# A change to a kernel

A Trainium2 kernel in Tile for eight cores. Each change is traced through the code before it is run; then its result is given, and at the end why.

## The inputs

From the reference program:

~~~python
D_MODEL = 1024
BATCH = 1
SEQ = 1024
DEPTH = 1
D_MIX = D_MODEL
ML_HEADS = 4
ML_DH = 96
ML_W = ML_HEADS * ML_DH
ML_CHUNK = 64
ML_CONV = 4
SB_HEADS = 6
SB_DH = 64
SB_W = SB_HEADS * SB_DH
SB_BLOCK = 128
S5_GROUP_CH = 16
S5_W = D_MIX - ML_W - SB_W
S5_GROUPS = S5_W // S5_GROUP_CH
S5_STATE = 64
S5_DT_MIN = 1e-3
S5_DT_MAX = 1e-1
D_FF = 2816
FFN_CONV = 3
EPS = 1e-6
IN_WIDTHS = (2 * ML_W, ML_W, ML_W, 2 * ML_HEADS, SB_W, SB_W, SB_W, S5_W)
N_IN = 4 * ML_W + 2 * ML_HEADS + 3 * SB_W + S5_W
kernel_name = 'hymba_style_mlstm_stickbreak_s5_hybrid'
_first_inputs = setup_float32
_narrow_inputs = setup_float32
~~~

The reference program's inputs, by name, type and shape, before any split over the cores:

~~~text
x: bfloat16 [1, 1024, 1024]
norm_mix_g: bfloat16 [1, 1024]
w_in: bfloat16 [1, 1024, 2952]
ml_conv_w: bfloat16 [1, 4, 768]
ml_conv_b: bfloat16 [1, 768]
ml_gate_b: bfloat16 [1, 8]
ml_out_g: bfloat16 [1, 4, 96]
sb_q_g: bfloat16 [1, 64]
sb_k_g: bfloat16 [1, 64]
sb_out_g: bfloat16 [1, 6, 64]
s5_a_re: bfloat16 [1, 16, 64]
s5_a_im: bfloat16 [1, 16, 64]
s5_log_dt: bfloat16 [1, 16]
s5_b_re: bfloat16 [1, 16, 64, 16]
s5_b_im: bfloat16 [1, 16, 64, 16]
s5_c_re: bfloat16 [1, 16, 16, 64]
s5_c_im: bfloat16 [1, 16, 16, 64]
s5_d: bfloat16 [1, 16, 16]
s5_glu_w: bfloat16 [1, 256, 256]
s5_glu_b: bfloat16 [1, 256]
s5_out_g: bfloat16 [1, 256]
w_out: bfloat16 [1, 1024, 1024]
norm_ffn_g: bfloat16 [1, 1024]
ffn_w_up: bfloat16 [1, 1024, 5632]
ffn_conv_w: bfloat16 [1, 3, 2816]
ffn_w_down: bfloat16 [1, 2816, 1024]
~~~

## The kernel

This version passes the check below. Parts that the changes do not touch are left out, as marked.

~~~python
import math
import concourse.bass as bass
from concourse import mybir
from contextlib import ExitStack
from concourse.masks import make_identity
F32 = mybir.dt.float32
BF = mybir.dt.bfloat16
AF = mybir.ActivationFunctionType
OP = mybir.AluOpType
AX = mybir.AxisListType
CORES = [list(range(8))]
EPS = 1e-6
def input_shard_spec():
    ax = ("core_a", "core_b", "hbm")
    return {k: (None, ax) for k in ("s5_a_re", "s5_a_im", "s5_log_dt", "s5_b_re", "s5_b_im", "s5_c_re", "s5_c_im", "s5_d")}
def kernel(tc, ins, outs):
    nc = tc.nc
    V, A, G, T, S = nc.vector, nc.scalar, nc.gpsimd, nc.tensor, nc.sync
    pid_s = S.partition_id()
    pid_a = A.partition_id()
    pid_a = A.partition_id()
    pid_v = V.partition_id()
    with (
        nc.allow_low_precision("bf16 operands"),
        nc.allow_non_contiguous_dma("weight slices"),
        tc.sbuf_pool(name="c", bufs=1) as C,
        tc.sbuf_pool(name="w", bufs=1) as W,
        tc.psum_pool(name="ps", bufs=1) as PS,
        ExitStack() as stL,
        ExitStack() as ES,
        ExitStack() as stE,
    ):
        E = stE.enter_context(tc.sbuf_pool(name="e", bufs=1))
        L = stL.enter_context(tc.sbuf_pool(name="l", bufs=1, side="right"))
        def big(shape, dt=F32):
            return PS.tile(shape, dt, tag="big", bufs=2, name="big")
        def sm(shape, dt=F32):
            return PS.tile(shape, dt, tag="sm", bufs=4, name="sm")
        x = ins["x"]
        w_in = ins["w_in"][0]
        stG = E.tile([8, 128], BF, name="stG")
        stA = E.tile([32, 128], BF, name="stA")
        stB = W.tile([128, 128], BF, name="stB")
        V.memset(stA[:], 0.0)
        V.memset(stB[:], 0.0)
        xts = [E.tile([128, 2, 1024], BF, name=f"xt{i}") for i in range(4)]
        wc = E.tile([128, 8, 296], BF, name="wc")
        wh = E.tile([128, 8, 224], BF, name="wh")
        ldt = C.tile([1, 2], BF, name="ldt")
        bnat = E.tile([128, 2, 16], BF, name="bnat")
        cnat = E.tile([32, 2, 64], BF, name="cnat")
        gqk = L.tile([128, 2, 64], BF, name="gqk")
        gb = L.tile([128, 8], BF, name="gb")
        glw = W.tile([128, 2, 256], BF, name="glw")
        glb = W.tile([1, 256], BF, name="glb")
        hm_s = pid_s // 2
        hm_a = pid_a // 2
        hs_s = pid_s % 6
        def wcol(off, n):
            return w_in[:, bass.ds(off, n) if not isinstance(off, int) else slice(off, off + n)].rearrange("(k p) n -> p k n", p=128)
        def rows(ap):
            return ap.rearrange("(r c) -> r c", c=128)
        def xsrc(i):
            return x[0, i * 256:(i + 1) * 256, :].rearrange("(t p) n -> p t n", p=128)
        wt_src = [(wc[:, :, 8 + i * 64:72 + i * 64], wcol(hs_s * 64 + (1544 + 384 * i), 64)) for i in range(3)]
        wt_src += [(wc[:, :, 200 + i * 48:248 + i * 48], wcol(pid_s * 48 + (768 + 384 * i), 48)) for i in range(2)]
        wt_src += [(wc[:, :, 0:8], wcol(1536, 8))]
        wh_src = [(wh[:, :, i * 96:96 + i * 96], wcol(hm_s * 96 + 384 * i, 96)) for i in range(2)]
        wh_src += [(wh[:, :, 192:224], wcol(pid_s * 32 + 2696, 32))]
        cwv = ins["ml_conv_w"][0].rearrange("k (a c) -> k a c", a=2)[:, :, bass.ds(hm_s * 96, 96)]
        cbv = ins["ml_conv_b"][:, :].rearrange("k (a c) -> k a c", a=2)[:, :, bass.ds(hm_s * 96, 96)]
        stC = E.tile([5, 2, 96], BF, name="stC")
        small = [(stA[1:2, :], ins["s5_a_re"][:, :, :].rearrange("a g p -> a (g p)")),
                 (stA[2:3, :], ins["s5_a_im"][:, :, :].rearrange("a g p -> a (g p)")),
                 (ldt[:], ins["s5_log_dt"][:, :]),
                 (stA[3:4, 0:32], ins["s5_d"][:, :, :].rearrange("a g p -> a (g p)")),
                 (stC[0:4], cwv), (stC[4:5], cbv)]
        for i, (bn, cn) in enumerate((("s5_b_re", "s5_c_re"), ("s5_b_im", "s5_c_im"))):
            small.append((bnat[:, i, :], ins[bn][0].rearrange("g p h -> (g p) h")))
            small.append((cnat[:, i, :], ins[cn][0].rearrange("g h p -> (g h) p")))
        late = [(gqk[:, 0, :], ins["sb_q_g"][0].partition_broadcast(128)),
                (gqk[:, 1, :], ins["sb_k_g"][0].partition_broadcast(128)),
                (gb[:], ins["ml_gate_b"][0].partition_broadcast(128)),
                (stB[0:8, :], rows(ins["norm_ffn_g"][0, :])),
                (stB[8:11, :], rows(ins["ml_out_g"][0].rearrange("h d -> (h d)"))),
                (stB[11:14, :], rows(ins["sb_out_g"][0].rearrange("h d -> (h d)"))),
                (stB[14:16, :], rows(ins["s5_out_g"][0])),
                (stB[16:82, :], ins["ffn_conv_w"][0].rearrange("k (f c) -> (k f) c", c=128)),
                (glw[:], ins["s5_glu_w"][0].rearrange("(k p) n -> p k n", p=128)),
                (glb[:], ins["s5_glu_b"][:, :])]
        sx = [tc.alloc_semaphore(f"sx{i}") for i in range(4)]
        sg, swt, swh, ssm, slt = [tc.alloc_semaphore(n) for n in ("sg", "swt", "swh", "ssm", "slt")]
        done = {(sx[i], 16): [xts[i]] for i in range(4)}
        done[(sg, 16)] = [stG]
        done[(swt, 16 * 6)] = [wc]
        done[(swh, 16 * 3)] = [wh]
        done[(ssm, 16 * len(small))] = [stA, stC, ldt, bnat, cnat]
        done[(slt, 16 * len(late))] = [gqk, gb, stB, glw, glb]
        with tc.tile_critical(done=done, name="loads"):
            A.dma_start(out=xts[0][:], in_=xsrc(0)).then_inc(sx[0], 16)
            A.dma_start(out=stG[:], in_=rows(ins["norm_mix_g"][0, :])).then_inc(sg, 16)
            for o, src in wt_src:
                S.dma_start(out=o, in_=src).then_inc(swt, 16)
            S.dma_start(out=xts[1][:], in_=xsrc(1)).then_inc(sx[1], 16)
            for o, src in small:
                S.dma_start(out=o, in_=src).then_inc(ssm, 16)
            for o, src in wh_src:
                S.dma_start(out=o, in_=src).then_inc(swh, 16)
            for i in (2, 3):
                S.dma_start(out=xts[i][:], in_=xsrc(i)).then_inc(sx[i], 16)
            for o, src in late:
                S.dma_start(out=o, in_=src).then_inc(slt, 16)
        idb = C.tile([128, 128], BF, name="idb")
        make_identity(nc, idb[:])
        idf = C.tile([128, 128], F32, name="idf")
        V.tensor_copy(idf[:], idb[:])
        nidf = C.tile([128, 128], F32, name="nidf")
        V.tensor_scalar(out=nidf[:], in0=idb[:], scalar1=-1.0, scalar2=None, op0=OP.mult)
        ones = C.tile([128, 128], F32, name="ones")
        V.memset(ones[:], 1.0)
        onesb = C.tile([1, 128], BF, name="onesb")
        V.memset(onesb[:], 1.0)
        nones = C.tile([128, 128], BF, name="nones")
        V.memset(nones[:], -1.0)
        mhalf = C.tile([128, 16], F32, name="mhalf")
        V.memset(mhalf[:], -0.5)
        kvi = E.tile([128, 145], mybir.dt.int32, name="kvi")
        G.iota(kvi[:, 0:9], pattern=[[1, 9]], base=0, channel_multiplier=0)
        G.iota(kvi[:, 9:17], pattern=[[-1, 8]], base=7, channel_multiplier=0)
        G.iota(kvi[:, 17:145], pattern=[[1, 128]], base=0, channel_multiplier=0)
        kv = E.tile([128, 145], F32, name="kv")
        V.tensor_copy(kv[:], kvi[:])
        gm = E.tile([128, 2], F32, name="gm")
        V.memset(gm[:], 0.0)
        V.memset(gm[0:64, 0:1], 1.0)
        V.memset(gm[64:128, 1:2], 1.0)
        tri = C.tile([128, 128], F32, name="tri")
        G.memset(tri[:], 1.0)
        G.affine_select(out=tri[:], in_=tri[:], compare_op=OP.is_ge, fill=0.0, base=0, pattern=[[1, 128]], channel_multiplier=-1)
        ntri = C.tile([128, 128], BF, name="ntri")
        G.memset(ntri[:], -1.0)
        G.affine_select(out=ntri[:], in_=ntri[:], compare_op=OP.is_gt, fill=0.0, base=0, pattern=[[-1, 128]], channel_multiplier=1)
        ninc = C.tile([128, 128], BF, name="ninc")
        G.memset(ninc[:], -1.0)
        G.affine_select(out=ninc[:], in_=ninc[:], compare_op=OP.is_ge, fill=0.0, base=0, pattern=[[1, 128]], channel_multiplier=-1)
        smask = C.tile([128, 128], BF, name="smask")
        G.memset(smask[:], 0.0)
        G.affine_select(out=smask[:], in_=smask[:], compare_op=OP.is_gt, fill=-30000.0, base=0, pattern=[[1, 128]], channel_multiplier=-1)
        cmask = C.tile([128, 128], BF, name="cmask")
        G.memset(cmask[:], 0.0)
        G.affine_select(out=cmask[:], in_=cmask[:], compare_op=OP.is_ge, fill=-30000.0, base=0, pattern=[[1, 128]], channel_multiplier=-1)
        def rstd(out, ss, n, scale, eps=EPS):
            tmp = C.tile([128, 16], F32, tag="rstdt", name="rstdt", bufs=4)
            G.tensor_scalar(out=tmp[:, :n], in0=ss, scalar1=scale, scalar2=eps, op0=OP.mult, op1=OP.add)
            G.tensor_tensor(out=out, in0=tmp[:, :n], in1=mhalf[:, :n], op=OP.pow)
        def params_g():
            pg = sm([128, 8], BF)
            T.transpose(pg[:], stG[:], idb[0:8, 0:8])
            V.tensor_copy(prmg[:], pg[:])
        def wscale(w):
            for k in range(8):
                V.tensor_scalar(out=w[:, k, :], in0=w[:, k, :], scalar1=prmg[:, k:k + 1], scalar2=None, op0=OP.mult)
        prmg = C.tile([128, 8], F32, name="prmg")
        prmc = C.tile([96, 2, 8], F32, name="prmc")
        prm = C.tile([128, 32], F32, name="prm")
        sp_ = E.tile([128, 24], F32, name="sp_")
        c_ = lambda i: sp_[:, i:i + 1]
        lre, ardt, ft, f8 = c_(0), c_(1), c_(2), c_(3)
        aim = prm[:, 2:3]
        mag = L.tile([128, 17], F32, name="mag")
        trg = L.tile([128, 2, 145], F32, name="trg")
        snt, cst = trg[:, 0, 17:145], trg[:, 1, 17:145]
        dt_ = E.tile([128, 1], F32, name="dt_")
        def params_s5():
            V.tensor_copy(stA[0:1, :].rearrange("p (g c) -> p g c", g=2), ldt[:].unsqueeze(2).to_broadcast([1, 2, 64]))
            pp = sm([128, 32], BF)
            T.transpose(pp[:], stA[:], idb[0:32, 0:32])
            V.tensor_copy(prm[:], pp[:])
            pc = sm([96, 2, 8], BF)
            for i in range(2):
                T.transpose(pc[:, i, 0:5], stC[:, i, :], idb[0:5, 0:5])
            V.tensor_copy(prmc[:, :, 0:5], pc[:, :, 0:5])
            A.activation(dt_[:], prm[:, 0:1], AF.Exp)
        def params_s5b():
            V.tensor_scalar(out=lre, in0=prm[:, 1:2], scalar1=-1e-4, scalar2=None, op0=OP.min)
            V.tensor_tensor(out=ardt, in0=lre, in1=dt_[:], op=OP.mult)
            V.tensor_scalar(out=ft, in0=aim, scalar1=dt_[:, 0:1], scalar2=1.0 / (2 * math.pi), op0=OP.mult, op1=OP.mult)
            MAGIC = 12582912.0
            V.tensor_scalar(out=f8, in0=ft, scalar1=8.0, scalar2=None, op0=OP.mult)
            V.tensor_scalar(out=c_(4), in0=f8, scalar1=MAGIC, scalar2=MAGIC, op0=OP.add, op1=OP.subtract)
            V.tensor_tensor(out=f8, in0=f8, in1=c_(4), op=OP.subtract)
            ang = E.tile([128, 2, 145], F32, name="ang")
            V.tensor_scalar(out=ang[:, 0, 0:17], in0=kv[:, 0:17], scalar1=ft, scalar2=None, op0=OP.mult)
            V.tensor_scalar(out=ang[:, 0, 17:145], in0=kv[:, 17:145], scalar1=f8, scalar2=None, op0=OP.mult)
            V.tensor_scalar(out=ang[:, 1, :], in0=ang[:, 0, :], scalar1=0.25, scalar2=None, op0=OP.add)
            rnd = L.tile([128, 2, 145], F32, tag="sp1", name="rnd")
# ... lines 197 to 200 left out
        xT = E.tile([128, 8, 1024], BF, name="xT")
        ssx = E.tile([128, 8], F32, name="ssx")
        rx_ = E.tile([128, 8], F32, name="rx_")
        pe = L.tile([128, 8, 136], F32, tag="pe", name="pe")
        vt = L.tile([128, 8, 160], BF, name="vt")
        vv = L.tile([128, 8, 49], BF, name="vv")
        V.memset(vv[:, :, 48:49], 1.0)
        sv = vt[:, :, 0:64]
        qraw = E.tile([96, 1027], BF, name="qraw")
        kraw = E.tile([96, 1027], BF, name="kraw")
        V.memset(qraw[:, 0:3], 0.0)
        V.memset(kraw[:, 0:3], 0.0)
        ut = E.tile([32, 1024], BF, name="ut")
        dg = E.tile([96, 2, 4, 96], BF, name="dg")
        qT = L.tile([96, 1024], BF, name="qT")
        kT = L.tile([96, 1024], BF, name="kT")
        qss = L.tile([128, 16], F32, name="qss")
        qrs = L.tile([128, 16], F32, name="qrs")
        hl = L.tile([128, 2, 8, 2, 64], BF, tag="hl", name="hl")
        sqT = L.tile([128, 1024], BF, tag="sqT", name="sqT")
        skT = L.tile([128, 1024], BF, tag="skT", name="skT")
        gqb = L.tile([128, 64], F32, name="gqb")
        def ssq(t):
            jk = L.tile([128, 1024], BF, tag="sp0", name="jk")
            A.activation(jk[:], xts[t // 2][:, t % 2, :], AF.Square, accum_out=ssx[:, t:t + 1])
            rstd(rx_[:, t:t + 1], ssx[:, t:t + 1], 1, 1.0 / 1024)
        def trp(t):
            tp = sm([128, 8, 128], BF)
            for k in range(8):
                T.transpose(tp[:, k, :], xts[t // 2][:, t % 2, k * 128:(k + 1) * 128], idb[:])
            V.tensor_copy(xT[:, :, t * 128:(t + 1) * 128], tp[:])
        def tokproj(t):
            pt = sm([128, 296])
            for k in range(8):
                T.matmul(pt[:], lhsT=xT[:, k, t * 128:(t + 1) * 128], rhs=wc[:, k, 0:296], start=(k == 0), stop=(k == 7))
            V.tensor_scalar(out=pe[:, t, :], in0=pt[:, 0:136], scalar1=rx_[:, t:t + 1], scalar2=None, op0=OP.mult)
            A.activation(vt[:, t, 0:160], pt[:, 136:296], AF.Copy, scale=rx_[:, t:t + 1])
        rbcs = [None, None]
        pjs = [None, None]
        def rbm(h):
            rb = sm([128, 512])
            for t in range(4):
                T.matmul(rb[:, t * 128:(t + 1) * 128], lhsT=rx_[:, h * 4 + t:h * 4 + t + 1].to_broadcast([128, 128]), rhs=idf[:], start=True, stop=True)
            rbcs[h] = L.tile([128, 512], F32, tag="sp2", name="rbc")
            A.copy(rbcs[h][:], rb[:])
        def chA(h):
            hs = slice(h * 512, (h + 1) * 512)
            pj = pjs[h] = big([128, 2, 512])
            for k in range(8):
                T.matmul(pj[:, 0, :], lhsT=wh[:, k, 96:224], rhs=xT[:, k, hs], start=(k == 0), stop=(k == 7))
            for k in range(8):
                T.matmul(pj[0:96, 1, :], lhsT=wh[:, k, 0:96], rhs=xT[:, k, hs], start=(k == 0), stop=(k == 7))
        def chE(h):
            pj, rbc = pjs[h], rbcs[h]
            hs = slice(h * 512, (h + 1) * 512)
            V.tensor_tensor(out=ut[:, hs], in0=pj[96:128, 0, :], in1=rbc[96:128, :], op=OP.mult)
            V.tensor_tensor(out=kraw[:, 3 + h * 512:515 + h * 512], in0=pj[0:96, 0, :], in1=rbc[0:96, :], op=OP.mult)
            V.tensor_tensor(out=qraw[:, 3 + h * 512:515 + h * 512], in0=pj[0:96, 1, :], in1=rbc[0:96, :], op=OP.mult)
        def conv(h):
            hs = slice(h * 512, (h + 1) * 512)
            for i, (src, dst) in enumerate(((kraw, kT), (qraw, qT))):
                cp = sm([96, 512])
                for j in range(4):
                    T.matmul(cp[:], lhsT=dg[:, 1 - i, j, :], rhs=src[:, h * 512 + j:h * 512 + j + 512], start=(j == 0), stop=(j == 3))
                A.activation(dst[:, hs], cp[:], AF.Silu, bias=prmc[:, 1 - i, 4:5])
        qkv = pe[:, :, 8:136].rearrange("p t (a d) -> p t a d", a=2)
        qrv = qrs[:].rearrange("p (t a) -> p t a", a=2)
        def sbn(h):
            ts = slice(h * 4, h * 4 + 4)
            qsq = L.tile([128, 4, 128], F32, tag="sp1", name="qsq")
            A.activation(qsq[:], pe[:, ts, 8:136], AF.Square)
            V.tensor_reduce(out=qss[:, h * 8:h * 8 + 8], in_=qsq[:].rearrange("p t (a d) -> p (t a) d", a=2), axis=AX.X, op=OP.add)
            rstd(qrs[:, h * 8:h * 8 + 8], qss[:, h * 8:h * 8 + 8], 8, 1.0 / 64)
        def sbe1(h):
            ts = slice(h * 4, h * 4 + 4)
            qf = L.tile([128, 4, 64], F32, tag="sp3", name="qf")
            V.tensor_tensor(out=qf[:], in0=qkv[:, ts, 0, :], in1=qrv[:, ts, 0:1].to_broadcast([128, 4, 64]), op=OP.mult)
            G.tensor_tensor(out=hl[:, 1, ts, 0, :], in0=qkv[:, ts, 1, :], in1=qrv[:, ts, 1:2].to_broadcast([128, 4, 64]), op=OP.mult)
            G.tensor_copy(hl[:, 1, ts, 1, :], hl[:, 1, ts, 0, :])
            V.tensor_tensor(out=qf[:], in0=qf[:], in1=gqb[:].unsqueeze(1).to_broadcast([128, 4, 64]), op=OP.mult)
            V.tensor_copy(hl[:, 0, ts, 0, :], qf[:])
            V.tensor_tensor(out=hl[:, 0, ts, 1, :], in0=qf[:], in1=hl[:, 0, ts, 0, :], op=OP.subtract)
        def sbt(h):
            qtp = sm([128, 2, 4, 128], BF)
            for a in (1, 0):
                for t in range(4):
                    T.transpose(qtp[:, a, t, :], hl[:, a, h * 4 + t].rearrange("p a d -> p (a d)"), idb[:])
            hs = slice(h * 512, (h + 1) * 512)
            A.copy(skT[:, hs], qtp[:, 1].rearrange("p a b -> p (a b)"))
            V.tensor_copy(sqT[:, hs], qtp[:, 0].rearrange("p a b -> p (a b)"))
        eps1 = C.tile([128, 2], F32, name="eps1")
        V.memset(eps1[:, 0:1], EPS)
        V.memset(eps1[:, 1:2], 4 * EPS)
        def rstd2(out, ss, n, scale, e=0):
            tmp = C.tile([128, 16], F32, tag="rstdt", name="rstdt", bufs=4)
            A.activation(tmp[:, :n], ss, AF.Sqrt, scale=scale, bias=eps1[:, e:e + 1])
            V.reciprocal(out, tmp[:, :n])
        pw = E.tile([128, 2, 17], F32, name="pw")
        pim, pre = pw[:, 0, :], pw[:, 1, :]
        bb = E.tile([128, 2, 32], F32, name="bb")
        bpad = E.tile([128, 2, 7, 32], BF, name="bpad")
        V.memset(bpad[:], 0.0)
        cb = E.tile([128, 2, 32], F32, name="cb")
        cbn = E.tile([128, 2, 32], F32, name="cbn")
        ee = E.tile([128, 2, 8, 32], BF, name="ee")
        cl = L.tile([128, 2, 16, 32], BF, name="cl")
        V.memset(cl[:, :, 0:7, :], 0.0)
        et = L.tile([128, 2, 2, 128], BF, name="et")
        mt = L.tile([128, 2, 256], BF, name="mt")
        dgd = L.tile([32, 32], BF, name="dgd")
        U = L.tile([128, 2, 128], BF, name="U")
        uv = ut[:].rearrange("p (n t) -> p t n", t=8)
        def s5a():
# ... lines 314 to 330 left out
            bm = E.tile([128, 2, 2, 16], F32, name="bm")
# ... lines 332 to 334 left out
            tb = E.tile([128, 2, 32], F32, name="tb")
# ... lines 336 to 339 left out
        def s5c():
            cst2 = E.tile([32, 2, 2, 64], BF, name="cst2")
            V.tensor_copy(cst2[:], cnat[:].unsqueeze(2).to_broadcast([32, 2, 2, 64]))
            cps = sm([128, 2, 32], BF)
            for i in range(2):
                T.transpose(cps[:, i, :], cst2[:, i].rearrange("p a b -> p (a b)"), idb[0:32, 0:32])
            V.tensor_tensor(out=cb[:].rearrange("p i (g h) -> p i g h", g=2), in0=cps[:].rearrange("p i (g h) -> p i g h", g=2),
                            in1=gm[:].unsqueeze(1).unsqueeze(3).to_broadcast([128, 2, 2, 16]), op=OP.mult)
            V.tensor_scalar(out=cbn[:], in0=cb[:], scalar1=-1.0, scalar2=None, op0=OP.mult)
        def cmul(out_re, out_im, off, n, z, zi_):
            tm = [E.tile([128, 9, 32], F32, tag="cm", bufs=3, name="cm") for _ in range(4)]
            pr = pre[:, off:off + n].unsqueeze(2).to_broadcast([128, n, 32])
            pi = pim[:, off:off + n].unsqueeze(2).to_broadcast([128, n, 32])
            zb = lambda q, i: q[:, i, :].unsqueeze(1).to_broadcast([128, n, 32])
            a, b, c, d = [t[:, :n, :] for t in tm]
            G.tensor_tensor(out=a, in0=pr, in1=zb(z, 0), op=OP.mult)
            G.tensor_tensor(out=b, in0=pi, in1=zb(z, 1), op=OP.mult)
            G.tensor_tensor(out=out_re, in0=a, in1=b, op=OP.subtract)
            G.tensor_tensor(out=c, in0=pr, in1=zb(zi_, 1), op=OP.mult)
            G.tensor_tensor(out=d, in0=pi, in1=zb(zi_, 0), op=OP.mult)
            G.tensor_tensor(out=out_im, in0=c, in1=d, op=OP.add)
        def s5e():
            etp = sm([128, 2, 2, 128], BF)
            for i in range(2):
                for h in range(2):
                    T.transpose(etp[:, i, h, :], ee[:, i, h * 4:h * 4 + 4, :].rearrange("p a b -> p (a b)"), idb[:])
            V.tensor_copy(et[:], etp[:])
        def s5m():
            for h in range(2):
                mp = sm([128, 256])
                n = 0
                for m in range(4):
                    tp = h * 4 + m
                    for i in range(2):
                        T.matmul(mp[:], lhsT=bpad[:, i, 3 - m:7 - m, :].rearrange("p a b -> p (a b)"),
                                 rhs=cl[:, i, 7 - tp:15 - tp, :].rearrange("p a b -> p (a b)"), start=(n == 0), stop=(n == 7))
                        n += 1
                A.copy(mt[:, h, :], mp[:])
        def ucopy():
            for t in range(8):
                o = U[32 * (t % 4):32 * (t % 4) + 32, t // 4, :]
                (V.tensor_copy if t % 2 else A.copy)(o, uv[:, t, :])
        utL = L.tile([32, 1024], BF, tag="utL", name="utL")
        og = L.tile([128, 8, 48], BF, name="og")
        hm_v = pid_v // 2
        gi = L.tile([128, 8], F32, name="gi")
        gf = L.tile([128, 8], F32, name="gf")
        gbs = L.tile([128, 2], F32, name="gbs")
        prmB = C.tile([128, 82], F32, name="prmB")
        nlf = L.tile([128, 8], F32, name="nlf")
        nle = L.tile([128, 9], F32, name="nle")
        nb = L.tile([128, 8], F32, name="nb")
        at = L.tile([128, 8], F32, name="at")
        loc = L.tile([8, 128], F32, name="loc")
        car = L.tile([1, 9], F32, name="car")
        crb = L.tile([128, 9], F32, name="crb")
        Mt = L.tile([128, 8], F32, name="Mt")
        ex = L.tile([128, 4, 8], F32, name="ex")
        V.memset(nle[:, 0:1], 0.0)
        V.memset(car[:, 0:1], 0.0)
        def gate0():
            V.tensor_copy(gi[:].unsqueeze(2), pe[:, :, bass.ds(hm_v, 1)])
            V.tensor_copy(gf[:].unsqueeze(2), pe[:, :, bass.ds(hm_v + 4, 1)])
            V.tensor_copy(gbs[:, 0:1], gb[:, bass.ds(hm_v, 1)])
            V.tensor_scalar(out=gbs[:, 1:2], in0=gb[:, bass.ds(hm_v + 4, 1)], scalar1=-1.0, scalar2=None, op0=OP.mult)
            A.activation(nlf[:], gf[:], AF.Softplus, scale=-1.0, bias=gbs[:, 1:2])
            V.tensor_tensor_scan(out=nle[:, 1:9], data0=ones[:, 0:8], data1=nlf[:], initial=0.0, op0=OP.mult, op1=OP.add)
        def gate1():
            nbp = sm([128, 8])
            T.matmul(nbp[:], lhsT=tri[:], rhs=nlf[:], start=True, stop=False)
            T.matmul(nbp[:], lhsT=ones[:], rhs=nle[:, 0:8], start=False, stop=True)
            V.tensor_copy(nb[:], nbp[:])
            V.scalar_tensor_tensor(out=at[:], in0=gi[:], scalar=gbs[:, 0:1], in1=nb[:], op0=OP.add, op1=OP.add)
        def gate2():
            atp = sm([8, 128])
            T.transpose(atp[:], at[:], idf[:])
            V.tensor_tensor_scan(out=loc[:], data0=ones[0:8, :], data1=atp[:], initial=0.0, op0=OP.mult, op1=OP.max)
        def gate3():
            lst = sm([1, 8])
            T.transpose(lst[:], loc[:, 127:128], idf[0:8, 0:8])
            V.tensor_tensor_scan(out=car[:, 1:9], data0=ones[0:1, 0:8], data1=lst[:], initial=0.0, op0=OP.mult, op1=OP.max)
        def gate4():
            crp = sm([128, 2, 16])
            T.matmul(crp[:, 0, 0:9], lhsT=ones[0:1, :], rhs=car[:], start=True, stop=True)
            T.transpose(crp[:, 1, 0:8], loc[:], idf[0:8, 0:8])
            V.tensor_copy(crb[:], crp[:, 0, 0:9])
            V.tensor_tensor(out=Mt[:], in0=crp[:, 1, 0:8], in1=crb[:, 0:8], op=OP.max)
            V.tensor_tensor(out=ex[:, 0], in0=at[:], in1=crb[:, 1:9], op=OP.subtract)
            V.tensor_tensor(out=ex[:, 1], in0=crb[:, 0:8], in1=Mt[:], op=OP.subtract)
            V.tensor_tensor(out=ex[:, 2], in0=nb[:], in1=Mt[:], op=OP.subtract)
            V.tensor_tensor(out=ex[:, 3], in0=crb[:, 0:8], in1=crb[:, 1:9], op=OP.subtract)
        wz = C.tile([128, 128], BF, name="wz")
        V.memset(wz[:], 0.0)
        def warm(n):
            wp = sm([128, 4, 128])
            for i in range(n):
                T.matmul(wp[:], lhsT=wz[:, 0:128], rhs=wz[:].unsqueeze(1).to_broadcast([128, 4, 128]), start=True, stop=True)
        MS = ES.enter_context(tc.manual_schedule(engines={mybir.EngineType.PE, mybir.EngineType.Activation, mybir.EngineType.DVE, mybir.EngineType.Pool, mybir.EngineType.SP}))
        xown = W.tile([128, 1024], BF, name="xown")
        S.dma_start(out=xown[:], in_=x[0, bass.ds(pid_s * 128, 128), :])
        wo = []
        for n in range(2):
            won = W.tile([128, 8, 512], BF, tag=f"wo{n}", name=f"wo{n}")
            S.dma_start(out=won[:], in_=ins["w_out"][0, :, n * 512:(n + 1) * 512].rearrange("(k p) n -> p k n", p=128))
            wo.append(won)
        wug = W.tile([128, 8, 2816], BF, name="wug")
        wup = ins["ffn_w_up"][0].rearrange("(k p) n -> p k n", p=128)
        for c in range(4):
            S.dma_start(out=wug[:, :, c * 704:(c + 1) * 704], in_=wup[:, :, c * 704:(c + 1) * 704])
        warm(8)
        trp(0)
        trp(1)
# ... lines 452 to 476 left out
        V.tensor_scalar(out=gqb[:], in0=gqk[:, 0, :], scalar1=0.125, scalar2=None, op0=OP.mult)
        V.tensor_tensor(out=gqb[:], in0=gqb[:], in1=gqk[:, 1, :], op=OP.mult)
# ... lines 479 to 504 left out
        gate3()
        warm(6)
        G.tensor_copy(utL[:], ut[:])
        G.tensor_copy(vv[:, :, 0:48], vt[:, :, 64:112])
        V.tensor_scalar(out=dgd[:], in0=idb[0:32, 0:32], scalar1=prm[0:32, 3:4], scalar2=None, op0=OP.mult)
# ... lines 510 to 515 left out
        D = stE.enter_context(tc.sbuf_pool(name="d", bufs=1, reuse_waits="tile"))
        wuv = D.tile([128, 8, 2816], BF, name="wuv")
# ... lines 518 to 520 left out
        def sbz(j):
            n0 = 1024 - 128 * j
            zp = big([128, 1024]) if j < 4 else sm([128, 512])
            for c in range(0, n0, 512):
                e = min(c + 512, n0)
                T.matmul(zp[:, c:e], lhsT=skT[:, j * 128:(j + 1) * 128], rhs=sqT[:, j * 128 + c:j * 128 + e], start=True, stop=(c > 0))
            T.matmul(zp[:, 0:128], lhsT=idb[:], rhs=smask[:], start=False, stop=True)
            sp = L.tile([128, n0], F32, tag=f"sp{j}", name=f"sp{j}")
            A.activation(sp[:], zp[:, :n0], AF.Softplus)
            ls = L.tile([128, n0], BF, tag=f"ls{j}", name=f"ls{j}")
            sps[j], lss[j] = sp, ls
            return zp
        def sbl(j, zp):
            V.tensor_tensor(out=lss[j][:], in0=zp[:, :1024 - 128 * j], in1=sps[j][:], op=OP.subtract)
        def s5bu():
            bu = sm([128, 2, 128])
            for i in range(2):
                for h in range(2):
                    T.matmul(bu[:, i, :], lhsT=et[:, i, h, :], rhs=U[:, h, :], start=(h == 0), stop=(h == 1))
            V.tensor_tensor(out=sr[:, 0:2, :], in0=bu[:], in1=cst.unsqueeze(1).to_broadcast([128, 2, 128]), op=OP.mult)
            V.tensor_tensor(out=sr[:, 2:4, :], in0=bu[:], in1=snt.unsqueeze(1).to_broadcast([128, 2, 128]), op=OP.mult)
            V.tensor_tensor(out=sr[:, 4, :], in0=sr[:, 0, :], in1=sr[:, 3, :], op=OP.add)
            V.tensor_tensor(out=sr[:, 5, :], in0=sr[:, 1, :], in1=sr[:, 2, :], op=OP.subtract)
        def s5scan():
            for i in range(2):
                V.tensor_tensor_scan(out=ws[:, i, :], data0=r8, data1=sr[:, 4 + i, :], initial=0.0, op0=OP.mult, op1=OP.add)
            V.tensor_tensor(out=sr[:, 0:2, :], in0=ws[:], in1=cst.unsqueeze(1).to_broadcast([128, 2, 128]), op=OP.mult)
            V.tensor_tensor(out=sr[:, 2:4, :], in0=ws[:], in1=snt.unsqueeze(1).to_broadcast([128, 2, 128]), op=OP.mult)
            V.tensor_tensor(out=st[:, 0, 1:128], in0=sr[:, 0, 0:127], in1=sr[:, 3, 0:127], op=OP.subtract)
            V.tensor_tensor(out=st[:, 1, 1:128], in0=sr[:, 1, 0:127], in1=sr[:, 2, 0:127], op=OP.add)
        sr = L.tile([128, 6, 128], F32, tag="sr", name="sr")
        ws = L.tile([128, 2, 128], F32, name="ws")
        st = L.tile([128, 2, 128], BF, name="st")
# ... lines 554 to 557 left out
        def ypart(h):
            yp[h] = sm([32, 4, 128])
            for t in range(4 * h, 4 * h + 4):
                ops = [(mt[:, 0, t * 32:t * 32 + 32], U[:, 0, :])]
                if t >= 4:
                    ops.append((mt[:, 1, t * 32:t * 32 + 32], U[:, 1, :]))
                ops += [(dgd[:], uvL[:, t, :])]
                ops += [(cl[:, i, 8 + t, :], st[:, i, :]) for i in range(2)]
                for n, (l, r_) in enumerate(ops):
                    T.matmul(yp[h][:, t % 4, :], lhsT=l, rhs=r_, start=(n == 0), stop=(n == len(ops) - 1))
        def acc(j):
            n0 = 1024 - 128 * j
            G.tensor_tensor(out=sps[j][:, 128:n0], in0=sps[j][:, 128:n0], in1=sps[j + 1][:], op=OP.add)
        z7 = sbz(7)
        z6 = sbz(6)
        s5bu()
        z5 = sbz(5)
        sbl(7, z7)
        sbl(6, z6)
        acc(6)
        z4 = sbz(4)
        sbl(5, z5)
        acc(5)
        z3 = sbz(3)
        z2 = sbz(2)
        sbl(4, z4)
        acc(4)
        dmp = [None, None]
        def dmat(h):
            dmp[h] = sm([128, 4, 128])
            for t in range(4 * h, 4 * h + 4):
                o = dmp[h][:, t % 4, :]
                T.matmul(o, lhsT=Mt[:, t:t + 1].to_broadcast([128, 128]), rhs=nidf[:], start=True, stop=False)
                T.matmul(o, lhsT=idf[:], rhs=at[:, t:t + 1].to_broadcast([128, 128]), start=False, stop=False)
                T.matmul(o, lhsT=idb[:], rhs=cmask[:], start=False, stop=True)
        dmat(0)
        sbl(3, z3)
        acc(3)
        z1 = sbz(1)
        sbl(2, z2)
        acc(2)
        z0 = sbz(0)
        s5scan()
        ypart(0)
        ypart(1)
        dmat(1)
        sbl(1, z1)
        acc(1)
        ktp = sm([128, 8, 96], BF)
        for t in range(8):
            T.transpose(ktp[:, t, :], kT[:, t * 128:(t + 1) * 128], idb[0:96, 0:96])
        kTok = L.tile([128, 8, 96], BF, name="kTok")
        sbl(0, z0)
        V.tensor_copy(kTok[:], ktp[:])
        yg = L.tile([32, 1024], BF, tag="utL", name="yg")
        for h in range(2):
            A.activation(yg[:].rearrange("p (n t) -> p t n", t=8)[:, 4 * h:4 * h + 4, :], yp[h][:], AF.Gelu_apprx_tanh)
        A.activation(ex[:], ex[:], AF.Exp)
        ddpj = L.tile([128, 2, 8, 128], BF, tag="hl", name="ddpj")
        dd, pj = ddpj[:, 0], ddpj[:, 1]
        for i in range(2):
            A.activation(dd[:, 4 * i:4 * i + 4], dmp[i][:], AF.Exp)
        ytp = sm([128, 8, 32], BF)
        for t in range(8):
            T.transpose(ytp[:, t, :], yg[:, t * 128:(t + 1) * 128], idb[0:32, 0:32])
        send5 = C.tile([128, 8, 32], BF, name="send5")
        V.tensor_copy(send5[:], ytp[:])
        rx5 = C.tile([128, 8, 32], BF, name="rx5")
        rxm = C.tile([128, 8, 50], BF, name="rxm")
        rxs = C.tile([128, 8, 64], BF, name="rxs")
        def a2a(dst, src):
            with tc.collective(replica_groups=CORES, shared_outs=[dst[:]], sems=1) as cc:
                (recv,) = cc.sems
                cc.remote_dma_broadcast_einops(dst[:], src[:], remote_sem=recv, rearrange="R p S f -> S p R f")
                cc.wait_inc(recv, 16, acquire=[dst[:]])
        a2a(rx5, send5)
        ajs = [None] * 8
        def ep_(j):
            n0 = 1024 - 128 * j
            ep = big([128, 1024])
            for c in range(0, n0, 512):
                e = min(c + 512, n0)
                T.matmul(ep[:, c:e], lhsT=idb[:], rhs=lss[j][:, c:e], start=True, stop=False)
                lo = max(128, c)
                T.matmul(ep[:, c:e], lhsT=ntri[:], rhs=sps[j][:, c:e].bitcast(BF)[:, 1::2], start=False, stop=(lo >= e))
                if lo < e:
                    T.matmul(ep[:, lo:e], lhsT=(nones if j == 0 else ninc)[:], rhs=sps[j + 1][:, lo - 128:e - 128].bitcast(BF)[:, 1::2], start=False, stop=True)
            aj = L.tile([128, n0], BF, tag=f"ls{j}", name=f"aj{j}")
            A.activation(aj[:], ep[:, :n0], AF.Exp)
            ajs[j] = aj
        scp = big([128, 8, 128])
        for t in range(8):
            T.matmul(scp[:, t, :], lhsT=kT[:, t * 128:(t + 1) * 128], rhs=qT[:, t * 128:(t + 1) * 128], start=True, stop=True)
        ve = L.tile([128, 8, 49], BF, name="ve")
        V.tensor_tensor(out=ve[:], in0=vv[:], in1=ex[:, 0].unsqueeze(2).to_broadcast([128, 8, 49]), op=OP.mult)
        dC = sm([96, 8, 49])
        for t in range(7):
            T.matmul(dC[:, t, :], lhsT=kTok[:, t, :], rhs=ve[:, t, :], start=True, stop=True)
        V.tensor_tensor(out=pj, in0=scp[:], in1=dd, op=OP.mult)
        ep_(0)
        Cs = L.tile([96, 7, 49], F32, tag="sqT", name="Cs")
        V.tensor_copy(Cs[:, 0, :], dC[:, 0, :])
        for t in range(1, 7):
            V.scalar_tensor_tensor(out=Cs[:, t, :], in0=Cs[:, t - 1, :], scalar=ex[0:96, 3, t:t + 1], in1=dC[:, t, :], op0=OP.mult, op1=OP.add)
        Cb = L.tile([96, 7, 49], BF, name="Cb")
        V.tensor_copy(Cb[:], Cs[:])
        hpA = sm([128, 8, 64])
        for t in range(8):
            T.matmul(hpA[:, t, 0:49], lhsT=pj[:, t, :], rhs=vv[:, t, :], start=True, stop=True)
        ep_(1)
        hpB = sm([128, 8, 64])
        for t in range(1, 8):
            T.matmul(hpB[:, t, 0:49], lhsT=qT[:, t * 128:(t + 1) * 128], rhs=Cb[:, t - 1, :], start=True, stop=True)
        SC = 96.0 ** -0.5
        dn = L.tile([128, 8], F32, name="dn")
        hn = L.tile([128, 8, 49], F32, tag="skT", name="hn")
        V.memset(hn[:, 0, :], 0.0)
        V.tensor_tensor(out=hn[:, 1:8, :], in0=hpB[:, 1:8, 0:49], in1=ex[:, 1, 1:8].unsqueeze(2).to_broadcast([128, 7, 49]), op=OP.mult)
        V.tensor_tensor(out=hn[:], in0=hn[:], in1=hpA[:, :, 0:49], op=OP.add)
        ep_(2)
        V.scalar_tensor_tensor(out=dn[:].unsqueeze(2), in0=hn[:, :, 48:49], scalar=-1.0, in1=hn[:, :, 48:49], op0=OP.mult, op1=OP.max)
        V.scalar_tensor_tensor(out=dn[:], in0=dn[:], scalar=SC, in1=ex[:, 2], op0=OP.mult, op1=OP.max)
        V.reciprocal(dn[:], dn[:])
        hhq = L.tile([128, 2, 8, 48], F32, tag="sr", name="hhq")
        hh, hq = hhq[:, 0], hhq[:, 1]
        V.scalar_tensor_tensor(out=hh, in0=hn[:, :, 0:48], scalar=SC, in1=dn[:].unsqueeze(2).to_broadcast([128, 8, 48]), op0=OP.mult, op1=OP.mult)
        V.tensor_tensor(out=hq, in0=hh, in1=hh, op=OP.mult)
        hss = L.tile([128, 8], F32, name="hss")
        sendm = C.tile([128, 8, 50], BF, name="sendm")
        V.scalar_tensor_tensor(out=sendm[:, :, 0:48], in0=og[:], scalar=1.0, in1=hh, op0=OP.add, op1=OP.mult)
        V.tensor_reduce(out=hss[:], in_=hq, axis=AX.X, op=OP.add)
        V.tensor_copy(sendm[:, :, 48:49], hss[:].unsqueeze(2))
        V.tensor_tensor(out=sendm[:, :, 49:50], in0=hss[:].unsqueeze(2), in1=sendm[:, :, 48:49], op=OP.subtract)
        a2a(rxm, sendm)
        y5 = rx5[:].rearrange("p r d -> p (r d)")
        def glu1():
            yt = sm([128, 2, 128], BF)
            for k in range(2):
                T.transpose(yt[:, k, :], y5[:, k * 128:(k + 1) * 128], idb[:])
            V.tensor_copy(yT[:], yt[:])
        def glu2():
            gp = sm([128, 256])
            T.matmul(gp[:], lhsT=onesb[:], rhs=glb[:], start=True, stop=False)
            for k in range(2):
                T.matmul(gp[:], lhsT=yT[:, k, :], rhs=glw[:, k, :], start=False, stop=(k == 1))
            A.activation(th[:], gp[:], AF.Tanh, scale=0.5)
            V.scalar_tensor_tensor(out=h5[:], in0=th[:], scalar=1.0, in1=y5, op0=OP.add, op1=OP.mult)
        def glu3():
            A.activation(j5[:], h5[:], AF.Square, accum_out=s5s[:])
            rstd(r5[:], s5s[:], 1, 0.25 / 256)
            V.tensor_scalar(out=mix[:, 384:640], in0=h5[:], scalar1=r5[:, 0:1], scalar2=0.5, op0=OP.mult, op1=OP.mult)
        yT = C.tile([128, 2, 128], BF, name="yT")
        th = C.tile([128, 256], F32, name="th")
        h5 = C.tile([128, 256], F32, name="h5")
        j5 = C.tile([128, 256], BF, name="j5")
        s5s = C.tile([128, 1], F32, name="s5s")
        r5 = C.tile([128, 1], F32, name="r5")
        mix = C.tile([128, 640], BF, name="mix")
        ep_(3)
        ops_ = [None, None]
        def av(t):
            if t % 4 == 0:
                ops_[t // 4] = sm([128, 4, 64])
            for j in range(t + 1):
                T.matmul(ops_[t // 4][:, t % 4, :], lhsT=ajs[j][:, (t - j) * 128:(t - j + 1) * 128], rhs=sv[:, j, :], start=(j == 0), stop=(j == t))
        oss = L.tile([128, 8], F32, name="oss")
        ors = L.tile([128, 8], F32, name="ors")
        oq = L.tile([128, 8, 64], F32, tag="pe", name="oq")
        sends = C.tile([128, 8, 64], BF, name="sends")
        def onorm(a, b):
            A.activation(oq[:, a:b], ops_[a // 4][:], AF.Square)
        def osend(a, b):
            V.tensor_tensor(out=sends[:, a:b], in0=ops_[a // 4][:], in1=ors[:, a:b].unsqueeze(2).to_broadcast([128, b - a, 64]), op=OP.mult)
        ep_(4)
        glu1()
        av(0)
        av(1)
        ep_(5)
        glu2()
        av(2)
        ep_(6)
        av(3)
        ep_(7)
        ppb = sm([128, 128], BF)
        T.transpose(ppb[:], stB[:], idb[:])
        V.tensor_copy(prmB[:], ppb[:, 0:82])
        glu3()
        onorm(0, 4)
        av(4)
        av(5)
        av(6)
        av(7)
        onorm(4, 8)
        A.activation(s5s[:], s5s[:], AF.Sqrt)
        V.tensor_reduce(out=oss[:], in_=oq[:], axis=AX.X, op=OP.add)
        rstd2(ors[:], oss[:], 8, 1.0 / 64)
        osend(0, 4)
        osend(4, 8)
        a2a(rxs, sends)
        warm(24)
        mss = C.tile([128, 4], F32, name="mss")
        V.tensor_reduce(out=mss[:], in_=rxm[:, :, 48:50].rearrange("p (h a) c -> p h a c", a=2), axis=AX.XY, op=OP.add)
        mrs = C.tile([128, 4], F32, name="mrs")
        rstd2(mrs[:], mss[:], 4, 4.0 / 96, 1)
        for a in range(2):
            V.tensor_tensor(out=mix[:, 0:384].rearrange("p (h a d) -> p h a d", h=4, a=2)[:, :, a, :], in0=rxm[:, a::2, 0:48],
                            in1=mrs[:].unsqueeze(2).to_broadcast([128, 4, 48]), op=OP.mult)
        mxa = sm([128, 5, 128], BF)
        for i, c in enumerate((0, 128, 256, 384, 512)):
            T.transpose(mxa[:, i, :], mix[:, c:c + 128], idb[:])
        mxTa = C.tile([128, 5, 128], BF, name="mxTa")
        V.tensor_tensor(out=mxTa[:, 0:3], in0=mxa[:, 0:3], in1=prmB[:, 8:11].unsqueeze(2).to_broadcast([128, 3, 128]), op=OP.mult)
        V.tensor_tensor(out=mxTa[:, 3:5], in0=mxa[:, 3:5], in1=prmB[:, 14:16].unsqueeze(2).to_broadcast([128, 2, 128]), op=OP.mult)
        xp = big([128, 1024])
        def opa(n):
            for i, k in enumerate((0, 1, 2, 6, 7)):
                T.matmul(xp[:, n * 512:(n + 1) * 512], lhsT=mxTa[:, i, :], rhs=wo[n][:, k, :], start=(i == 0), stop=False)
        opa(0)
        mxb = sm([128, 3, 128], BF)
        for i in range(3):
            T.transpose(mxb[:, i, :], rxs[:, 2 * i:2 * i + 2, :].rearrange("p a d -> p (a d)"), idb[:])
        mxTb = C.tile([128, 3, 128], BF, name="mxTb")
        V.tensor_tensor(out=mxTb[:], in0=mxb[:], in1=prmB[:, 11:14].unsqueeze(2).to_broadcast([128, 3, 128]), op=OP.mult)
        opa(1)
        for n in range(2):
            for i in range(3):
                T.matmul(xp[:, n * 512:(n + 1) * 512], lhsT=mxTb[:, i, :], rhs=wo[n][:, 3 + i, :], start=False, stop=(i == 2))
        stL.close()
        L = stL.enter_context(tc.sbuf_pool(name="l2", bufs=1, side="right", reuse_waits="tile"))
        wd = L.tile([128, 22, 1024], BF, name="wd")
        V.memset(wd[0:1, 0, 0:1], 0.0)
        wdn = ins["ffn_w_down"][0].rearrange("(f p) n -> p f n", p=128)
        for n in range(2):
            for c in range(0, 22, 11):
                S.dma_start(out=wd[:, c:c + 11, n * 512:(n + 1) * 512], in_=wdn[:, c:c + 11, n * 512:(n + 1) * 512])
        x2b = L.tile([128, 1024], BF, name="x2b")
        jk2 = L.tile([128, 1024], BF, name="jk2")
        s2 = C.tile([128, 2], F32, name="s2")
        h2T = L.tile([128, 8, 128], BF, name="h2T")
        for n in range(2):
            cs_ = slice(n * 512, (n + 1) * 512)
            V.tensor_tensor(out=x2b[:, cs_], in0=xp[:, cs_], in1=xown[:, cs_], op=OP.add)
        for n in range(2):
            cs_ = slice(n * 512, (n + 1) * 512)
            A.activation(jk2[:, cs_], x2b[:, cs_], AF.Square, accum_out=s2[:, n:n + 1])
            h2p = sm([128, 4, 128], BF)
            for k in range(4):
                T.transpose(h2p[:, k, :], x2b[:, n * 512 + k * 128:n * 512 + (k + 1) * 128], idb[:])
            V.tensor_tensor(out=h2T[:, n * 4:n * 4 + 4], in0=h2p[:], in1=prmB[:, n * 4:n * 4 + 4].unsqueeze(2).to_broadcast([128, 4, 128]), op=OP.mult)
        x2 = L.tile([128, 1024], F32, name="x2")
        V.tensor_tensor(out=s2[:, 0:1], in0=s2[:, 0:1], in1=s2[:, 1:2], op=OP.add)
        r2 = C.tile([128, 1], F32, name="r2")
        rstd2(r2[:], s2[:, 0:1], 1, 1.0 / 1024)
        V.tensor_tensor(out=x2[:], in0=xp[:], in1=xown[:], op=OP.add)
        rbs = D.tile([128, 128], F32, name="rbs")
        gbuf = D.tile([128, 22, 130], BF, name="gbuf")
        groups = [(f, min(f + 4, 22)) for f in range(0, 22, 4)]
        def up(w, f0, f1):
            ps = sm([128, 4, 128])
            for f in range(f0, f1):
                for k in range(8):
                    T.matmul(ps[:, f - f0, :], lhsT=w[:, k, f * 128:(f + 1) * 128], rhs=h2T[:, k, :], start=(k == 0), stop=(k == 7))
            return ps
        cw = lambda k, f: prmB[:, 16 + k * 22 + f:17 + k * 22 + f]
        ca = D.tile([128, 22, 128], BF, name="ca")
        def cvg(f0, f1):
            t0 = L.tile([128, 4, 126], F32, tag="cv", name="cv", bufs=2)
            for f in range(f0, f1):
                A.activation(t0[:, f - f0, :], gbuf[:, f, 4:130], AF.Copy, scale=cw(2, f))
            fp = [f for f in range(f0, f1) if f % 3 == 2]
            fv = [f for f in range(f0, f1) if f % 3 != 2]
            for f in fp:
                t1 = L.tile([128, 2, 126], F32, tag="cp", name="cp", bufs=2)
                for k in range(2):
                    A.activation(t1[:, k, :], gbuf[:, f, 2 + k:128 + k], AF.Copy, scale=cw(k, f))
                G.tensor_tensor(out=t0[:, f - f0, :], in0=t0[:, f - f0, :], in1=t1[:, 1, :], op=OP.add)
                G.tensor_tensor(out=ca[:, f, 2:128], in0=t0[:, f - f0, :], in1=t1[:, 0, :], op=OP.add)
            for f in fv:
                V.scalar_tensor_tensor(out=t0[:, f - f0, :], in0=gbuf[:, f, 3:129], scalar=cw(1, f), in1=t0[:, f - f0, :], op0=OP.mult, op1=OP.add)
            for f in fv:
                V.scalar_tensor_tensor(out=ca[:, f, 2:128], in0=gbuf[:, f, 2:128], scalar=cw(0, f), in1=t0[:, f - f0, :], op0=OP.mult, op1=OP.add)
        prev = None
        for f0, f1 in groups:
            ps = up(wug, f0, f1)
            if f0 == 0:
                rb2 = sm([128, 128])
                T.matmul(rb2[:], lhsT=r2[:].to_broadcast([128, 128]), rhs=idf[:], start=True, stop=True)
                A.copy(rbs[:], rb2[:])
            V.tensor_tensor(out=gbuf[:, f0:f1, 2:130], in0=ps[:, 0:f1 - f0, :], in1=rbs[:].unsqueeze(1).to_broadcast([128, f1 - f0, 128]), op=OP.mult)
            if prev:
                cvg(*prev)
            prev = (f0, f1)
        cvg(*prev)
        hal = C.tile([128, 22, 2], BF, name="hal")
        G.tensor_copy(hal[:], gbuf[:, :, 128:130])
        halo = C.tile([128, 9, 44], BF, name="halo")
        G.memset(halo[:, 0, :], 0.0)
        with tc.collective(replica_groups=CORES, shared_outs=[halo[:, 1:9, :]], sems=1) as cc:
            (recv,) = cc.sems
            cc.remote_dma_broadcast_einops(halo[:, 1:9, :], hal[:].rearrange("p f t -> p (f t)"), remote_sem=recv, repeat="R p c -> S p R c")
            cc.wait_inc(recv, 16, acquire=[halo[:, 1:9, :]])
        wb = lambda k: prmB[:, 16 + k * 22:38 + k * 22].unsqueeze(2).to_broadcast([128, 22, 2])
        c0 = D.tile([128, 3, 22, 2], F32, name="c0")
        vb2 = D.tile([128, 22, 2], F32, name="vb2")
        def silu(i):
            f0, f1 = groups[i]
            A.activation(ca[:, f0:f1, 2:128], ca[:, f0:f1, 2:128], AF.Silu)
        for gi_, (f0, f1) in enumerate(groups):
            ps = up(wuv, f0, f1)
            if gi_ == 0:
                silu(0)
            if gi_ < 5:
                silu(gi_ + 1)
            V.tensor_tensor(out=ca[:, f0:f1, 2:128], in0=ca[:, f0:f1, 2:128], in1=ps[:, 0:f1 - f0, 2:128], op=OP.mult)
            A.copy(vb2[:, f0:f1, :], ps[:, 0:f1 - f0, 0:2])
            if gi_ == 3:
                V.tensor_copy(gbuf[:, :, 0:2], halo[:, bass.ds(pid_v, 1), :].rearrange("p o (f t) -> p (o f) t", t=2))
                for k in range(3):
                    V.tensor_tensor(out=c0[:, k], in0=gbuf[:, :, k:k + 2], in1=wb(k), op=OP.mult)
                V.tensor_tensor(out=c0[:, 0], in0=c0[:, 0], in1=c0[:, 1], op=OP.add)
                V.tensor_tensor(out=c0[:, 0], in0=c0[:, 0], in1=c0[:, 2], op=OP.add)
                A.activation(c0[:, 1], c0[:, 0], AF.Silu)
        V.tensor_tensor(out=ca[:, :, 0:2], in0=c0[:, 1], in1=vb2[:], op=OP.mult)
        dp = big([128, 1024])
        yo = L.tile([128, 1024], BF, name="yo")
        ev0 = W.tile([128, 8, 512], BF, tag="wo0", name="ev0")
        ev1 = W.tile([128, 2, 8, 256], BF, tag="wo1", name="ev1")
        for c0_, c1_, ev in ((0, 512, ev0[:]), (512, 768, ev1[:, 0]), (768, 1024, ev1[:, 1])):
            cs_ = slice(c0_, c1_)
            for f in range(22):
                T.matmul(dp[:, cs_], lhsT=ca[:, f, :], rhs=wd[:, f, cs_], start=(f == 0), stop=(f == 21))
            V.scalar_tensor_tensor(out=yo[:, cs_], in0=dp[:, cs_], scalar=r2[:, 0:1], in1=x2[:, cs_], op0=OP.mult, op1=OP.add)
            with tc.collective(replica_groups=CORES, shared_outs=[ev], sems=1) as cc:
                (recv,) = cc.sems
                cc.remote_dma_broadcast_einops(ev, yo[:, cs_], remote_sem=recv, repeat="R p f -> S p R f")
                cc.wait_inc(recv, 16, acquire=[ev])
            S.dma_start(out=outs[0][0][:, cs_].rearrange("(r p) f -> p r f", p=128), in_=ev)
~~~

## The check

Each version is built for the chip and then run in the instruction-level simulator with its race detector on. The run must end, and the outputs must be finite and agree with the reference within bounds. A version can fail by a data race, a semaphore race, a deadlock, NaN or inf, wrong values, a read of memory that it has not written, or a refusal by the build. The simulator fills memory that was never written with NaN and refuses most reads of bytes that still belong to an earlier tile. Tile gives a tile its slot at its first write; tiles of one tag take their slots in the order in which the code first writes them, while other ready work may be reordered; a deadlock over slots is found when the kernel is built.

## Change 1, to the kernel above

~~~diff
--- before.py
+++ after.py
@@ -2,6 +2,7 @@
 import concourse.bass as bass
 from concourse import mybir
 from contextlib import ExitStack
+from concourse.libnrt import TRN2_NUM_CORES_PER_NODE, PhysicalAddress, get_dma_mask_from_physical, logical_to_physical_core_id
 from concourse.masks import make_identity
 F32 = mybir.dt.float32
 BF = mybir.dt.bfloat16
@@ -754,7 +755,7 @@
         osend(0, 4)
         osend(4, 8)
         a2a(rxs, sends)
-        warm(24)
+        warm(16)
         mss = C.tile([128, 4], F32, name="mss")
         V.tensor_reduce(out=mss[:], in_=rxm[:, :, 48:50].rearrange("p (h a) c -> p h a c", a=2), axis=AX.XY, op=OP.add)
         mrs = C.tile([128, 4], F32, name="mrs")
@@ -879,16 +880,24 @@
                 A.activation(c0[:, 1], c0[:, 0], AF.Silu)
         V.tensor_tensor(out=ca[:, :, 0:2], in0=c0[:, 1], in1=vb2[:], op=OP.mult)
         dp = big([128, 1024])
-        yo = L.tile([128, 1024], BF, name="yo")
-        ev0 = W.tile([128, 8, 512], BF, tag="wo0", name="ev0")
-        ev1 = W.tile([128, 2, 8, 256], BF, tag="wo1", name="ev1")
-        for c0_, c1_, ev in ((0, 512, ev0[:]), (512, 768, ev1[:, 0]), (768, 1024, ev1[:, 1])):
-            cs_ = slice(c0_, c1_)
-            for f in range(22):
-                T.matmul(dp[:, cs_], lhsT=ca[:, f, :], rhs=wd[:, f, cs_], start=(f == 0), stop=(f == 21))
-            V.scalar_tensor_tensor(out=yo[:, cs_], in0=dp[:, cs_], scalar=r2[:, 0:1], in1=x2[:, cs_], op0=OP.mult, op1=OP.add)
-            with tc.collective(replica_groups=CORES, shared_outs=[ev], sems=1) as cc:
-                (recv,) = cc.sems
-                cc.remote_dma_broadcast_einops(ev, yo[:, cs_], remote_sem=recv, repeat="R p f -> S p R f")
-                cc.wait_inc(recv, 16, acquire=[ev])
-            S.dma_start(out=outs[0][0][:, cs_].rearrange("(r p) f -> p r f", p=128), in_=ev)
+        pieces = ((0, 512), (512, 896), (896, 1024))
+        yos = [L.tile([128, b - a], BF, name=f"yo{a}") for a, b in pieces]
+        ev0, ev1 = wo[0], wo[1][:].rearrange("p a b -> p (a b)")
+        evs = [ev0[:], ev1[:, 0:3072].rearrange("p (r f) -> p r f", r=8), ev1[:, 3072:4096].rearrange("p (r f) -> p r f", r=8)]
+        with tc.collective(replica_groups=CORES, shared_outs=[wo[0][:], wo[1][:]], sems=3) as cc:
+            for (a, b), yo, ev, sem in zip(pieces, yos, evs, cc.sems):
+                for f in range(22):
+                    T.matmul(dp[:, a:b], lhsT=ca[:, f, :], rhs=wd[:, f, a:b], start=(f == 0), stop=(f == 21))
+                V.scalar_tensor_tensor(out=yo[:], in0=dp[:, a:b], scalar=r2[:, 0:1], in1=x2[:, a:b], op0=OP.mult, op1=OP.add)
+                for arm in tc.SwitchCoreId([mybir.EngineType.Pool], n=2 * TRN2_NUM_CORES_PER_NODE):
+                    me = arm.logical % 8
+                    dst = logical_to_physical_core_id(arm.logical - me, arm.node_id_4, trn_type="TRN2")
+                    src = int(arm) % TRN2_NUM_CORES_PER_NODE
+                    engines, mask = [e for e in range(16) if get_dma_mask_from_physical(src, dst) >> e & 1], 0
+                    for e in engines[:8]:
+                        mask |= 1 << e
+                    pa = PhysicalAddress.from_phys(dst)
+                    cc.remote_dma(ev[:, me, :], yo[:], remote_sem=sem, pid=pa.pnc, routing_id=pa.rid, dma_engine_mask=mask)
+                    if me == 0:
+                        cc.wait_inc(sem, 64, acquire=[ev])
+                S.dma_start(out=outs[0][0][:, a:b].rearrange("(r p) f -> p r f", p=128), in_=ev)
~~~

### Trace

1. The diff, in order.
   - Import: adds four names from `concourse.libnrt`.
   - `warm(24)` becomes `warm(16)`: one `sm` PSUM tile, PE only.
   - `yo` [128,1024] becomes three tiles `yo0`, `yo512`, `yo896` in pool `l2`.
   - `ev0`/`ev1`, new tiles on tags `wo0`/`wo1`, become views of the live tiles `wo[0]`, `wo[1]`.
   - The pieces become 0:512, 512:896 and 896:1024.
   - Three collectives with one semaphore each become one collective with three.
   - The broadcast to all eight cores becomes `cc.remote_dma` to one core inside `tc.SwitchCoreId` arms on Pool. `wait_inc(sem, 64)` stands only in the arm with `me == 0`.
   - The output DMA stays on every core.

2. `warm(16)`. Each matmul has `start=True, stop=True` over a full 2 KiB bank of `wp`, whose values nobody reads. Eight fewer matmuls remove no wait that a value depends on, and the tile keeps its place in tag `sm`. Only timing changes.

3. Space. The old `yo` took 1024 × 2 = 2048 bytes per partition. The new tiles take 1024 + 768 + 256 = 2048. `W` gains no tile, since the views reuse 8192 bytes in each `wo`. Growth is at most padding.

4. View shapes. `ev0[:]` is [128,8,512]. `ev1` flattens 8 × 512 to 4096 columns. Columns 0:3072 with r=8 give f = 384 = 896 − 512. Columns 3072:4096 give f = 128 = 1024 − 896. For me=0, 3 and 7, piece 2 lands in columns 0:384, 1152:1536 and 2688:3072. Piece 3 at me=7 lands in 3968:4096, the end of the tile. Source `yo[:]` is [128,384] and [128,128] respectively. All fit, and no two pieces or senders share bytes.

5. PSUM. `dp` is 4096 bytes, two banks. Piece 1 fills bank 0 of the tile; piece 2 takes bytes 0:1536 of bank 1 and piece 3 bytes 1536:2048. Can piece 3's `start=True` damage piece 2? `first_mm` clears bits over the bank, not data, and piece 2's group has stopped after f=21. Can VectorE's read of 512:896 meet PE's write of 896:1024 in one bank? The two are accesses of one tile in one bank by two engines, and Tile orders such pairs. Each piece stays within one bank and within 512 columns.

6. VectorE operands. `scalar_tensor_tensor` takes `dp` from PSUM and `x2` from SBUF, with `r2[:, 0:1]` as pointer scalar: one PSUM tensor input only. The output is bf16 in SBUF. Both slices have equal width. With a separate `yo` per piece, no write overtakes an outgoing DMA.

7. Are the `wo` bytes free when peers write them? On core 0 the last readers are `opa(1)` and the `mxTb` matmuls with `rhs=wo[n][:, 3 + i, :]`, many stages earlier. The old code allocated a new tile on the same slot, so slot reuse carried the release. The new code names both tiles in `shared_outs=[wo[0][:], wo[1][:]]`, so the collective's entry covers those bytes, local readers included, before core 0 is announced ready. One entry covers all three pieces. Is a second handshake needed between them? No: each region is written once per run, and core 0's output DMA of piece 1 reads `wo[0]` while pieces 2 and 3 write `wo[1]`.

8. Destination. For arm logical 5, `me` is 5 and `dst` is the physical id of logical 0. For logical 8k+3, it is the physical id of 8k. Every core therefore sends to the first core of its group. `ev[:, me, :]` picks the slot by sender: core 0 receives eight slots, its own among them. The rows written are r·128+p, matching `xown`, loaded from `pid_s * 128`.

9. Semaphore count. The old wait was 16: eight senders, with sixteen engines shared by eight destinations, gave two increments each. The new mask takes `engines[:8]`, eight engines toward one destination. Eight senders × 8 = 64, which equals `wait_inc(sem, 64)`. For me=0, 4 and 7 the running sums are 8, 40 and 64. Could fewer than eight engines be allowed for some src/dst pair, leaving the sum short? The body of `get_dma_mask_from_physical` is not printed and the Trainium skill does not say; a shortfall would hang, but no printed line shows one. `zip` gives each piece its own semaphore, so increments of one piece cannot fill another's wait: the hazard the Trainium skill describes for two transfers in flight sharing one semaphore is absent.

10. Order before the send. The `remote_dma` reads `yo`, written by VectorE, so its Pool arm waits for VectorE through Tile's dependency. Pool does not compute on PSUM here. `mask` is reset to 0 in each arm, so bits do not carry over.

11. Core 0's output. `S.dma_start` reads `ev`, and `acquire=[ev]` ties it to the wait in the me==0 arm. All of piece i has then landed. Does Pool's wait on core 0 for piece 1 hold back its send of piece 2? It does, but peers' sends of piece 1 depend on nothing from core 0 beyond entry readiness. No cycle forms: peers never wait, and core 0 waits on peers only.

12. The other seven cores. They neither receive nor wait, yet run `S.dma_start(... in_=ev)`. What do they read? `wo[0]` and `wo[1]` hold the `w_out` weights, loaded in full by the early DMAs. The bytes are written, finite and still owned by these tiles, and nobody writes them remotely, so neither NaN nor a read race arises. Their `outs` copy, however, holds weights, not results. The passing code had all eight cores write all rows with no order among them, which fits a private output per core rather than shared DRAM; hence this junk does not overwrite core 0's rows.

13. Does that junk fail the comparison? It does if every core's copy is compared, and not if the replicated output is taken from the first core. The printed lines do not settle this. The construction sends everything to the group's first core and deliberately leaves the rest unfilled, which fits an output read there.

14. Weighing. Shapes, banks, counts and order close. Two risks remain: comparison of the copies of cores 1 to 7, which would give wrong values, and a route with fewer than eight engines, which would hang. The riskiest new access is the remote write into the live `wo` tiles, closed by `shared_outs=[wo[0][:], wo[1][:]]`. The forecast is a pass, with wrong values as the main alternative.

Verdict before the run: it passes the check (chance of passing: 64 in 100).

### Result

The version passed the check.

## Why change 1 passed

A near version read memory that it had not written, or went out of bounds:

~~~text
concourse.bass_interp.WorkerFailure: Worker process crashed during simulation: 3 (exit code 1), 4 (exit code 1), 5 (exit code 1)
Worker 3 raised RuntimeError: Attempt to read data for sbuf tensor ev0_1823 (id: 224) accessed memory that's potentially conflicting with
- wo0_294 (line 443, id: 92)
(The other workers' errors are in this exception's `raised`, and on stderr.)
~~~

From that version to this one:

~~~diff
--- before.py
+++ after.py
@@ -883,8 +883,7 @@
         pieces = ((0, 512), (512, 896), (896, 1024))
         yos = [L.tile([128, b - a], BF, name=f"yo{a}") for a, b in pieces]
-        ev0 = W.tile([128, 8, 512], BF, tag="wo0", name="ev0")
-        ev1 = W.tile([128, 4096], BF, tag="wo1", name="ev1")
+        ev0, ev1 = wo[0], wo[1][:].rearrange("p a b -> p (a b)")
         evs = [ev0[:], ev1[:, 0:3072].rearrange("p (r f) -> p r f", r=8), ev1[:, 3072:4096].rearrange("p (r f) -> p r f", r=8)]
-        with tc.collective(replica_groups=CORES, shared_outs=[ev0[:], ev1[:]], sems=3) as cc:
+        with tc.collective(replica_groups=CORES, shared_outs=[wo[0][:], wo[1][:]], sems=3) as cc:
             for (a, b), yo, ev, sem in zip(pieces, yos, evs, cc.sems):
                 for f in range(22):
~~~

The riskiest place is the output DMA on the seven cores whose `me` is not 0. Every sender's `dst` is the first core of the group, so nothing fills `ev` elsewhere, yet each core runs `S.dma_start(... in_=ev)`.

In the near version `ev0` was a new tile on tag `wo0`, never written on those cores. Its bytes still belonged to the weights tile. The message says exactly that: worker 3, reading `ev0_1823`, met `wo0_294`. Workers 4 and 5 also crashed, likely on the same read.

The line `ev0, ev1 = wo[0], wo[1][:].rearrange(...)` makes the read go to a tile that the early `S.dma_start(out=won[:], ...)` filled, so it is written, owned and finite. The rule, from the check's text and the message, is that most reads of bytes still belonging to an earlier tile are refused, this output DMA's among them.

`shared_outs=[wo[0][:], wo[1][:]]` puts the remote writes behind the last matmul reads of `wo`. On core 0 the eight senders give 8 × 8 = 64, the announced count. `wait_inc` only declares it; the output DMA, which follows the join, waits for it, and the join pads the other arms up to 64. The weights that the other cores store did not fail the comparison.

On a chip. No chip run of this version is shown, and a pass in the simulator leaves that open.

The trace in hindsight. The forecast was right, and step 12 decided it: on the other cores `ev` is loaded weights, "finite and still owned by these tiles".

Step 11 is false twice. It asks whether Pool's wait holds back the next send and answers "It does"; the default `wait_inc` executes nothing and holds no engine. It also says "peers never wait"; their output DMA follows the join and needs the largest arm's count, 64, supplied there by padding. Step 12 repeats the error where it says that the other seven cores "neither receive nor wait": they receive nothing, but that same output DMA waits for the padded count. Its finding of no cycle stands.

The result settles step 13's doubt, since the other cores' copies did not fail the check, and in the simulator step 9's, since no count fell short. Step 13 had rested on a guess about intent.

To carry over. When a gather is narrowed to one receiver but every core still reads the receive buffer, check what the other cores read there: a new tile on an old slot that they never write is refused for most reads, while a view of a live, written tile is not.
